# Zero-operand warm-up matmuls ahead of the first projection, and a re-ordering of the last head's softmax-like steps and output-projection tiles across ScalarE, VectorE and TensorE

A Trainium2 kernel in raw Bass, reviewed for correctness before it was run.

## The reference

~~~python
import math
import jax, jax.numpy as jnp
from jax import lax
import numpy as np
D_MODEL = 2048
BATCH = 1
SEQ = 512
DEPTH = 2
D_INNER_A = D_MODEL
SSD_HEAD_DIM = 64
SSD_HEADS = D_INNER_A // SSD_HEAD_DIM
SSD_GROUPS = 4
SSD_STATE = 128
SSD_CHUNK = 128
CONV_WIDTH = 4
CONV_DIM = D_INNER_A + 2 * SSD_GROUPS * SSD_STATE
D_INNER_B = D_MODEL
SGU_CHUNK = 128
SGU_GROUP_DIM = 128
SGU_GROUPS = D_INNER_B // SGU_GROUP_DIM
D_INNER_C = D_MODEL
SB_HEAD_DIM = 128
SB_HEADS = D_INNER_C // SB_HEAD_DIM
SB_BLOCK = 128
EVEN_IN = 2 * D_INNER_A + 2 * SSD_GROUPS * SSD_STATE + SSD_HEADS + 3 * D_INNER_B
ODD_IN = 4 * D_INNER_C
N_EVEN = (DEPTH + 1) // 2
N_ODD = DEPTH // 2
NORM_EPS = 1e-5
kernel_name = "hybrid_ssd_sgu_stickbreak_trunk"
def rms_norm(x, w, eps=NORM_EPS):
    xf = x.astype(jnp.float32)
    xf = xf * lax.rsqrt(jnp.mean(xf * xf, axis=-1, keepdims=True) + eps)
    return xf.astype(x.dtype) * w
def layer_norm(x, w, b, eps=NORM_EPS):
    xf = x.astype(jnp.float32)
    mu = jnp.mean(xf, axis=-1, keepdims=True)
    xc = xf - mu
    xf = xc * lax.rsqrt(jnp.mean(xc * xc, axis=-1, keepdims=True) + eps)
    return xf.astype(x.dtype) * w + b
def causal_depthwise_conv(x, w, b):
    c = x.shape[-1]
    k = w.shape[0]
    y = lax.conv_general_dilated(
        x, w[:, None, :], window_strides=(1,), padding=((k - 1, 0),),
        dimension_numbers=("NWC", "WIO", "NWC"), feature_group_count=c)
    return y + b
def ssd_scan(xs, dt, b_in, c_in, a_log, d_skip):
    bsz, s, _ = xs.shape
    nc, L = s // SSD_CHUNK, SSD_CHUNK
    G, R, P, N = SSD_GROUPS, SSD_HEADS // SSD_GROUPS, SSD_HEAD_DIM, SSD_STATE
    f32 = jnp.float32
    a = -jnp.exp(a_log.astype(f32))
    x_h = xs.reshape(bsz, s, SSD_HEADS, P).astype(f32)
    x_c = (x_h * dt[..., None]).reshape(bsz, nc, L, G, R, P)
    b_c = b_in.astype(f32).reshape(bsz, nc, L, G, N)
    c_c = c_in.astype(f32).reshape(bsz, nc, L, G, N)
    a_dt = (dt * a).reshape(bsz, nc, L, G, R)
    cs = jnp.cumsum(a_dt, axis=2)
    causal = jnp.tril(jnp.ones((L, L), dtype=bool))[None, None, :, :, None, None]
    seg = cs[:, :, :, None] - cs[:, :, None, :]
    decay = jnp.exp(jnp.where(causal, seg, -jnp.inf))
    scores = jnp.einsum("bclgn,bcsgn->bclsg", c_c, b_c)
    y_diag = jnp.einsum("bclsg,bclsgr,bcsgrp->bclgrp", scores, decay, x_c)
    end_decay = jnp.exp(cs[:, :, -1:] - cs)
    states = jnp.einsum("bclgn,bclgr,bclgrp->bcgrpn", b_c, end_decay, x_c)
    chunk_decay = jnp.exp(cs[:, :, -1])
    def step(h, inp):
        st, dec = inp
        return dec[..., None, None] * h + st, h
    h0 = jnp.zeros((bsz, G, R, P, N), f32)
    _, prev = lax.scan(step, h0, (jnp.moveaxis(states, 1, 0), jnp.moveaxis(chunk_decay, 1, 0)))
    prev = jnp.moveaxis(prev, 0, 1)
    y_off = jnp.einsum("bclgn,bcgrpn,bclgr->bclgrp", c_c, prev, jnp.exp(cs))
    y = (y_diag + y_off).reshape(bsz, s, SSD_HEADS, P) + x_h * d_skip.astype(f32)[:, None]
    return y.reshape(bsz, s, D_INNER_A).astype(xs.dtype)
def chunked_sgu(u, v, ln_w, ln_b, w_s, b_s):
    bsz, s, _ = u.shape
    nc = s // SGU_CHUNK
    u = jax.nn.gelu(u)
    v = layer_norm(jax.nn.gelu(v), ln_w, ln_b)
    v_c = v.reshape(bsz, nc, SGU_CHUNK, SGU_GROUPS, SGU_GROUP_DIM)
    w_causal = jnp.tril(w_s)
    mixed = jnp.einsum("gts,bcsgd->bctgd", w_causal, v_c) + b_s.T[:, :, None]
    return u * mixed.reshape(bsz, s, D_INNER_B)
def stick_breaking_attention(q, k, v):
    bsz, s, _, d = q.shape
    scale = d ** -0.5
    outs = []
    for blk in range(s // SB_BLOCK):
        q0, q1 = blk * SB_BLOCK, (blk + 1) * SB_BLOCK
        qb = q[:, q0:q1].astype(jnp.float32)
        kb = k[:, :q1].astype(jnp.float32)
        z = jnp.einsum("bthd,bshd->bhts", qb, kb) * scale
        mask = jnp.arange(q1)[None, :] < jnp.arange(q0, q1)[:, None]
        log_keep = jnp.where(mask, -jax.nn.softplus(z), 0.0)
        after = lax.cumsum(log_keep, axis=3, reverse=True) - log_keep
        w = jnp.where(mask, jnp.exp(jax.nn.log_sigmoid(z) + after), 0.0)
        outs.append(jnp.einsum("bhts,bshd->bthd", w.astype(v.dtype), v[:, :q1]))
    return jnp.concatenate(outs, axis=1)
def even_layer(h, w_in, conv_w, conv_b, dt_bias, a_log, d_skip, ssd_norm_w,
               sgu_ln_w, sgu_ln_b, sgu_w, sgu_b, w_out):
    proj = h @ w_in
    o1 = D_INNER_A
    o2 = o1 + CONV_DIM
    o3 = o2 + SSD_HEADS
    o4 = o3 + D_INNER_B
    o5 = o4 + D_INNER_B
    z_a, xbc, dt_raw, g_b, u_b, v_b = jnp.split(proj, [o1, o2, o3, o4, o5], axis=-1)
    xbc = jax.nn.silu(causal_depthwise_conv(xbc, conv_w, conv_b))
    xs, b_in, c_in = jnp.split(xbc, [D_INNER_A, D_INNER_A + SSD_GROUPS * SSD_STATE], axis=-1)
    dt = jax.nn.softplus(dt_raw.astype(jnp.float32) + dt_bias.astype(jnp.float32))
    y_a = ssd_scan(xs, dt, b_in, c_in, a_log, d_skip)
    y_a = rms_norm(y_a * jax.nn.silu(z_a), ssd_norm_w)
    y_b = chunked_sgu(u_b, v_b, sgu_ln_w, sgu_ln_b, sgu_w, sgu_b) * jax.nn.silu(g_b)
    return jnp.concatenate([y_a, y_b], axis=-1) @ w_out
def odd_layer(h, w_in, w_out):
    bsz, s, _ = h.shape
    q, k, v, g = jnp.split(h @ w_in, 4, axis=-1)
    shp = (bsz, s, SB_HEADS, SB_HEAD_DIM)
    y = stick_breaking_attention(q.reshape(shp), k.reshape(shp), v.reshape(shp))
    return (y.reshape(bsz, s, D_INNER_C) * jax.nn.silu(g)) @ w_out
def setup_inputs(seed: int = 0) -> dict:
    key = jax.random.key(seed)
    ks = jax.random.split(key, 20)
    f32 = jnp.float32
    nrm = lambda k, shp, sc: jax.random.normal(k, shp, f32) * sc
    dt = jnp.exp(jax.random.uniform(ks[5], (N_EVEN, SSD_HEADS), f32)
                 * (math.log(0.1) - math.log(0.001)) + math.log(0.001))
    return {
        "x": jax.random.normal(ks[0], (BATCH, SEQ, D_MODEL), f32),
        "norm_w": 1.0 + nrm(ks[1], (DEPTH, D_MODEL), 0.05),
        "final_norm_w": 1.0 + nrm(ks[2], (D_MODEL,), 0.05),
        "ev_w_in": nrm(ks[3], (N_EVEN, D_MODEL, EVEN_IN), D_MODEL ** -0.5),
        "ev_conv_w": nrm(ks[4], (N_EVEN, CONV_WIDTH, CONV_DIM), CONV_WIDTH ** -0.5),
        "ev_conv_b": nrm(ks[6], (N_EVEN, CONV_DIM), 0.02),
        "ev_dt_bias": dt + jnp.log(-jnp.expm1(-dt)),
        "ev_a_log": jnp.log(jax.random.uniform(ks[7], (N_EVEN, SSD_HEADS), f32, 1.0, 16.0)),
        "ev_d_skip": 1.0 + nrm(ks[8], (N_EVEN, SSD_HEADS), 0.1),
        "ev_ssd_norm_w": 1.0 + nrm(ks[9], (N_EVEN, D_INNER_A), 0.05),
        "ev_sgu_ln_w": 1.0 + nrm(ks[10], (N_EVEN, D_INNER_B), 0.05),
        "ev_sgu_ln_b": nrm(ks[11], (N_EVEN, D_INNER_B), 0.02),
        "ev_sgu_w": nrm(ks[12], (N_EVEN, SGU_GROUPS, SGU_CHUNK, SGU_CHUNK), SGU_CHUNK ** -0.5),
        "ev_sgu_b": 1.0 + nrm(ks[13], (N_EVEN, SGU_GROUPS, SGU_CHUNK), 0.1),
        "ev_w_out": nrm(ks[14], (N_EVEN, D_INNER_A + D_INNER_B, D_MODEL), (D_INNER_A + D_INNER_B) ** -0.5),
        "od_w_in": nrm(ks[15], (N_ODD, D_MODEL, ODD_IN), D_MODEL ** -0.5),
        "od_w_out": nrm(ks[16], (N_ODD, D_INNER_C, D_MODEL), D_INNER_C ** -0.5),
    }
def reference(x, norm_w, final_norm_w, ev_w_in, ev_conv_w, ev_conv_b, ev_dt_bias,
              ev_a_log, ev_d_skip, ev_ssd_norm_w, ev_sgu_ln_w, ev_sgu_ln_b,
              ev_sgu_w, ev_sgu_b, ev_w_out, od_w_in, od_w_out):
    h = x
    for layer in range(DEPTH):
        hn = rms_norm(h, norm_w[layer])
        i = layer // 2
        if layer % 2 == 0:
            delta = even_layer(hn, ev_w_in[i], ev_conv_w[i], ev_conv_b[i], ev_dt_bias[i],
                               ev_a_log[i], ev_d_skip[i], ev_ssd_norm_w[i], ev_sgu_ln_w[i],
                               ev_sgu_ln_b[i], ev_sgu_w[i], ev_sgu_b[i], ev_w_out[i])
        else:
            delta = odd_layer(hn, od_w_in[i], od_w_out[i])
        h = h + delta
    return rms_norm(h, final_norm_w)
_drawn_inputs = setup_inputs
def setup_inputs(seed=0):
    import zlib
    import numpy as np
    out = dict(_drawn_inputs(seed))
    spreads = {}
    factors = {'ev_conv_b': 3.199,
     'ev_sgu_ln_w': 7.038,
     'ev_sgu_ln_b': 27.805,
     'ev_ssd_norm_w': 2.742,
     'ev_sgu_b': 3.382}
    for name, (base, spread) in spreads.items():
        noise = np.random.default_rng([zlib.crc32(name.encode()), seed]).standard_normal(out[name].shape)
        drawn = base * np.exp(spread * noise) if base else spread * noise
        out[name] = __import__('jax').numpy.asarray(drawn.astype(out[name].dtype))
    for name, factor in factors.items():
        out[name] = (out[name] * factor).astype(out[name].dtype)
    return out
~~~

## The kernel before

This version passed the check below.

Parts that the change does not touch are left out, as marked.

~~~python
from contextlib import ExitStack
import numpy as np
import concourse.bass as bass
from concourse import mybir
P = 128
D = 2048
T = 512
KT = D // P
HK = KT // 2
NCH = T // P
HEADS_A, PD, GROUPS, NST = 32, 64, 4, 128
RH = HEADS_A // GROUPS
HEADS_C = 16
EPS = 1e-5
NCONV = 24
T_DT, T_B, T_C, T_X, T_Z, T_V, T_UG, T_OB, T_OA, T_AT, T_OO, T_END = (
    0, 1, 5, 9, 25, 41, 57, 89, 105, 121, 185, 201)
OUT_BY_POOL = (2, 5, 8, 11, 14)
X_PARTS = ((0, 1), (1, 4), (4, 8), (8, 12), (12, 16))
RING = 4
C_NW0, C_NW1, C_FNW, C_SSDW, C_CW, C_CB, C_D, C_DTB, C_ALOG, C_END = (
    0, 16, 32, 48, 64, 160, 184, 216, 217, 218)
def trunk(nc, xT, weights, table, shapes, sgu_wT, sgu_rows, out):
    F32, F32R = mybir.dt.float32, mybir.dt.float32r
    ALU, ACT = mybir.AluOpType, mybir.ActivationFunctionType
    ds = bass.ds
    z_dram = nc.dram_tensor("z_gate", (KT, P, T), F32, kind="Internal").ap()
    ya_dram = nc.dram_tensor("y_ssd", (KT, P, T), F32, kind="Internal").ap()
    v_dram = nc.dram_tensor("v_token_major", (KT, P, T), F32, kind="Internal").ap()
    cs_dram = nc.dram_tensor("cum_decay", (HEADS_A + RH, T), F32, kind="Internal").ap()
    ctx = ExitStack()
    with ctx:
        def sb(name, shape, dt=F32):
            return ctx.enter_context(nc.sbuf_tensor(name, shape, dt))
        def bank(name):
            return ctx.enter_context(nc.psum_tensor(name, [P, T], F32))
        def sem(name):
            return ctx.enter_context(nc.semaphore(name))
        w_raw = sb("w_raw", [P, RING, HK * P])
        w_hi = sb("w_hi", [P, RING, HK * P], F32R)
        w_lo = sb("w_lo", [P, RING, HK * P], F32R)
        a_hi = sb("a_hi", [P, KT, T], F32R)
        a_lo = sb("a_lo", [P, KT, T], F32R)
        big = sb("big", [P, KT, T])
        res = sb("res", [P, KT, T])
        work = sb("work", [P, 7900])
        def part(off, n):
            return work[:, off:off + n]
        ident, ones, causal, strict, negmask = (part(P * n, P) for n in range(5))
        tab = part(640, C_END)
        tok = part(860, 384).rearrange("p (q c h) -> p q c h", q=3, c=NCH)
        rstd = part(1244, T)
        ssum = part(1756, T)
        S0 = 2268
        def ws(off, n=T):
            return part(S0 + off, n)
        var_t, root_t, newt_t = ws(4096), ws(4608), ws(5120)
        cv = [ws(0), ws(512)]
        xs = [ws(1024), ws(1536)]
        dec = ws(0, 1024)
        ecs = ws(1024, 1024)
        x_st, xw, ysq = ws(2048), ws(2560), ws(3072)
        state = ws(3584)
        zya = ws(4096)
        smask = ws(4608, P)
        b_st, bt_st = ws(4736, P), ws(4864, P)
        vcv = ws(4992)
        csb = res[:, 12:14, :].rearrange("p a t -> p (a t)")
        stats = res[:, 14, 0:NCH * KT * 6].rearrange("p (c k s) -> p c k s", c=NCH, k=KT)
        def stats_flat(c, k):
            return res[:, 14, ds(k * 6 + c * KT * 6, 6)]
        end_decay = res[:, 14, 400:400 + RH]
        mv = res[:, 14, 384:392].rearrange("p (c s) -> p c s", c=NCH)
        vrs = res[:, 14, 392:400].rearrange("p (s c) -> p s c", s=2)
        vtok_st = res[:, 15, :]
        cu, cg, vst, mixt = ws(0), ws(512), [ws(1024), ws(1536)], ws(2048)
        sguw = [ws(2560, 512), ws(3072, 512)]
        hst = [ws(0), ws(512)]
        sq2 = [ws(1024), ws(1536)]
        ot = ws(2048)
        fvar, froot, frstd, fnewt = (part(S0 + 2560 + n * NCH, NCH) for n in range(4))
        q_t, k_t, v_t = ws(0), ws(512), ws(1024)
        v_new, v_cur = ws(1536), ws(2048)
        lsp, sc_t = ws(2560), ws(3072)
        w_t = ws(3584, 2048).rearrange("p (j t) -> p j t", j=NCH)
        dt_x, dt_e, dt_u, dt_l, dt_v, dt_a, dt_cs, dt_w, dt_m = (big[0:HEADS_A, n, :] for n in range(9))
        ea = work[0:HEADS_A, S0:S0 + 1]
        x_tok = big[:, :, :].rearrange("p k t -> p (k t)").rearrange("p (c f) -> p c f", c=NCH)
        b_tok = res[:, 8:12, :]
        acc = [bank("acc0"), bank("acc1")]
        p_tr, p_s0, p_s1, p_y, p_st, p_tv = (bank(n) for n in ("p_tr", "p_s0", "p_s1", "p_y", "p_st", "p_tv"))
        const_landed = sem("const_landed")
        shapes_landed = sem("shapes_landed")
        x_landed = [sem(f"x_landed{n}") for n in range(len(X_PARTS))]
        w_landed = [sem(f"w_landed{n}") for n in range(RING)]
        w_hi_ready = sem("w_hi_ready")
        w_ready = sem("w_ready")
        w_used = sem("w_used")
        a_hi_ready = sem("a_hi_ready")
        a_ready = sem("a_ready")
        evacuated = sem("evacuated")
        conv_done = sem("conv_done")
        act_done = sem("act_done")
        bc_stored = sem("bc_stored")
        tr_done = sem("tr_done")
        tr_free = sem("tr_free")
        dve_step, act_step, pool_step = sem("dve_step"), sem("act_step"), sem("pool_step")
        sq_ready = sem("sq_ready")
        sum_ready = sem("sum_ready")
        sum_done = sem("sum_done")
        var_ready = sem("var_ready")
        root_ready = sem("root_ready")
        dt_dve, dt_act = sem("dt_dve"), sem("dt_act")
        dt_ready = sem("dt_ready")
        cs_stored = sem("cs_stored")
        z_stored = [sem("z_stored0"), sem("z_stored1")]
        v_stored = sem("v_stored")
        cs_loaded, z_loaded, ya_stored = sem("cs_loaded"), sem("z_loaded"), sem("ya_stored")
        ecs_ready, end_ready, clamp_ready, dec_ready = (sem(n) for n in ("ecs_ready", "end_ready", "clamp_ready", "dec_ready"))
        bst_ready, x_ready, ce_ready, g_ready = (sem(n) for n in ("bst_ready", "x_ready", "ce_ready", "g_ready"))
        scores_done, y_done, states_done, y_gated = (sem(n) for n in ("scores_done", "y_done", "states_done", "y_gated"))
        state_ready = sem("state_ready")
        ysq_ready, ysq_added = sem("ysq_ready"), sem("ysq_added")
        stats_done = sem("stats_done")
        vtok_ready = sem("vtok_ready")
        ln_var, ln_root = sem("ln_var"), sem("ln_root")
        vst_loaded = [sem("vst_loaded0"), sem("vst_loaded1")]
        vnorm_ready = sem("vnorm_ready")
        mixin_ready, mix_done, yb_ready = sem("mixin_ready"), sem("mix_done"), sem("yb_ready")
        h_loaded = [sem("h_loaded0"), sem("h_loaded1")]
        h_ready = sem("h_ready")
        ya_loaded = [sem(f"ya_loaded{n}") for n in range(4)]
        hsq_ready, hsq_added = sem("hsq_ready"), sem("hsq_added")
        g_silu, vtr_done, vtr_copied, v_taken = (sem(n) for n in ("g_silu", "vtr_done", "vtr_copied", "v_taken"))
        z_done, l_ready, e_ready, w_soft = (sem(n) for n in ("z_done", "l_ready", "e_ready", "w_soft"))
        wtr_done, wtr_copied, pv_done, yo_ready = (sem(n) for n in ("wtr_done", "wtr_copied", "pv_done", "yo_ready"))
# ... lines 137 to 273 left out
        def _(act):
            A = nc.scalar.activation
# ... lines 276 to 294 left out
            def first_high_parts(src, scale_at, t):
                act.wait_ge(w_used, 2 * t[0] + 1)
                high_parts(src, scale_at, 0, HK)
                split(at(t, 2), (0,))
            for s in (ysq_ready, wtr_copied):
# ... lines 300 to 385 left out
            def u_and_g(tu, last=False):
# ... lines 387 to 390 left out
                if last:
                    act.wait_ge(yb_ready, HK)
                    first_high_parts(big, None, tg)
                else:
# ... lines 395 to 400 left out
            u_and_g((T_OB - 4, 0, None))
            u_and_g((T_OB - 2, 0, None), True)
            act.wait_ge(w_used, 2 * T_OB)
            act.wait_ge(yb_ready, KT - 1)
            high_parts(big, None, HK, KT - 1)
            act.wait_ge(yb_ready, KT)
            high_parts(big, None, KT - 1, KT)
# ... lines 408 to 417 left out
            for n in range(2, 4):
                act.wait_ge(ya_loaded[n], 16)
            high_parts(big, C_SSDW, HK, KT)
            split((T_OA + 1, 0, None), (1,))
            def square_h(par, f, ready, added):
# ... lines 423 to 436 left out
            act.wait_ge(w_used, 2 * T_AT)
            high_parts(res, C_NW1, HK, KT - 1)
            act.wait_ge(h_ready, 2 * KT)
            high_parts(res, C_NW1, KT - 1, KT)
            square_h(1, KT - 1, 2 * KT, KT - 2)
            split((T_AT + 1, 0, None), (1,))
            def softplus(j, h1):
                zb, n = (p_s1 if j == 1 else p_s0), (T if j == 2 else 3 * P)
                act.wait_ge(z_done, h1 * 3 + (j + 1))
# ... lines 446 to 464 left out
            def head(t, h, attend, slots=4):
                if attend:
                    nc.scalar.preload_act_table_set("natural_log_exp_and_others")
                for j in range(slots):
                    if attend and j < 3:
                        softplus(j, h - 1)
                    split(at(t, j + 2))
                    if attend and j < 3:
                        weigh(j, h - 1)
                    if j == 3:
                        silu_g(t, h)
                    if j == 0:
                        act.wait_ge(vtr_done, h + 1)
                        if attend:
                            act.wait_ge(v_taken, h)
                        A(v_new, p_tv[:, :], ACT.Copy).then_inc(vtr_copied, 1)
                    if attend and j < 3:
                        copy_weights(j, h - 1)
            root(3)
            head((T_AT, 0, None), 0, False)
            with act.Fori(1, HEADS_C - 1) as h:
                step.loop(h - 1, 7)
                head((T_AT, 4, h), h, True)
            step.end(HEADS_C - 2)
            last = HEADS_C - 1
            t = (T_AT + 4 * last, 0, None)
            head(t, last, True, 2)
            softplus(2, last - 1)
            split(at(t, 4))
            act.wait_ge(w_used, 2 * T_OO - 1)
            act.wait_ge(yo_ready, last)
            high_parts(big, None, 0, 4)
            weigh(2, last - 1)
            high_parts(big, None, 4, 6)
            copy_weights(2, last - 1)
            high_parts(big, None, 6, HK)
            split(at(t, 5), (0,))
            act.wait_ge(w_used, 2 * T_OO)
            high_parts(big, None, HK, last - 1)
            act.wait_ge(yo_ready, last + 1)
            high_parts(big, None, last - 1, last)
            split(at(t, 5), (1,))
            softplus(0, last)
            weigh(0, last)
            split(at(t, 6), (0,))
            copy_weights(0, last)
            softplus(1, last)
            weigh(1, last)
            copy_weights(1, last)
            softplus(2, last)
            weigh(2, last)
            copy_weights(2, last)
            silu_g(t, last)
            nc.scalar.preload_act_table_set("sqrt_and_others")
            act.wait_ge(yo_ready, HEADS_C + 1)
            high_parts(big, None, last, KT)
            split(at(t, 6), (1,))
            for f in range(KT):
                if f > 0:
                    split((T_OO + 2 + f, 0, None))
                square_h(f % 2, f, 2 * KT + f + 1, KT + f - 1)
                if f in OUT_BY_POOL:
                    A(res[:, f, :], res[:, f, :], ACT.Identity, scale=col(C_FNW, f)).then_inc(weighted, 1)
            act.wait_ge(fvar_ready, 1)
            A(froot, fvar, ACT.Sqrt).then_inc(froot_ready, 1)
            act.wait_ge(spread_done, 2)
            A(rstd, p_s0[:, :], ACT.Copy).then_inc(spread_copied, 1)
        @block.gpsimd
        def _(pool):
            TT = nc.gpsimd.tensor_tensor
            step = Steps(pool, pool_step)
            pool.wait_ge(shapes_landed, 16)
            for n in range(GROUPS):
                pool.wait_ge(act_done, T_B + n)
                nc.gpsimd.tensor_copy(res[:, n, :], xs[(T_B + n) % 2]).then_inc(bc_stored, 1)
            pool.wait_ge(sum_done, 1)
            nc.gpsimd.memset(ssum, 0.0).then_inc(ysq_added, 1)
            pool.wait_ge(act_done, T_Z - 1)
            pool.wait_ge(tr_free, T_Z - 4)
            for j in range(2):
                pool.wait_ge(z_stored[j], 16 * (KT // 2) + 16)
            def add_squares(c):
# ... lines 547 to 598 left out
            step(nc.gpsimd.memset(ssum, 0.0))
            pool.wait_ge(vtr_copied, 1)
            TT(v_cur, v_new, ones_row(T), ALU.mult).then_inc(v_taken, 1)
            with pool.Fori(1, HEADS_C) as h:
                pool.wait_ge(vtr_copied, h + 1)
                pool.wait_ge(pv_done, h + 1)
                TT(v_cur, v_new, ones_row(T), ALU.mult).then_inc(v_taken, 1)
# ... lines 606 to 613 left out
        @block.vector
        def _(dve):
            V = nc.vector
            step = Steps(dve, dve_step)
            def split(t, halves=(0, 1)):
                for h in halves:
                    if t[0] >= T_END:
                        break
                    s = slot(t, h)
                    dve.wait_ge(w_hi_ready, lin(t, 2, h + 1))
                    V.tensor_tensor(w_lo[:, s, :], w_raw[:, s, :], w_hi[:, s, :].bitcast(F32),
                                    ALU.subtract).then_inc(w_ready, 1)
            def low_parts(src, scale_at, n, first, end):
                for k in range(first, end):
                    dve.wait_ge(a_hi_ready, n * KT + k + 1)
                    hi = a_hi[:, k, :].bitcast(F32)
                    if scale_at is None:
                        V.tensor_tensor(a_lo[:, k, :], src[:, k, :], hi, ALU.subtract).then_inc(a_ready, 1)
                    else:
                        V.scalar_tensor_tensor(a_lo[:, k, :], src[:, k, :], col(scale_at, k), hi,
                                               ALU.mult, ALU.subtract).then_inc(a_ready, 1)
            def first_low_parts(src, scale_at, n, t):
                dve.wait_ge(w_used, 2 * t[0] + 1)
                low_parts(src, scale_at, n, 0, HK)
                split(at(t, 2), (0,))
            def inverse_root(n):
                dve.wait_ge(sum_done, n)
                V.tensor_scalar(var_t, p_st[:, :], 1.0 / D, EPS, ALU.mult, ALU.add).then_inc(var_ready, 1)
                dve.wait_ge(root_ready, n)
                step(V.reciprocal(rstd, root_t))
                step(V.tensor_tensor(newt_t, rstd, rstd, ALU.mult))
                step(V.tensor_tensor(newt_t, newt_t, var_t, ALU.mult))
                step(V.tensor_scalar(newt_t, newt_t, -0.5, 1.5, ALU.mult, ALU.add))
                step(V.tensor_tensor(rstd, rstd, newt_t, ALU.mult))
            def evacuate(t, dst):
                dve.wait_ge(w_used, lin(t, 2, 2))
                V.tensor_tensor(dst, bank_of(t)[:, :], rstd, ALU.mult).then_inc(evacuated, 1)
            for s in (state_ready, e_ready, yo_ready, g_ready, y_gated, stats_done):
                dve.sem_inc(s, 1)
            dve.wait_ge(const_landed, 16)
            for n, (first, end) in enumerate(X_PARTS):
                low_parts(big, C_NW0, 0, first, end)
                if n < 2:
                    split((0, 0, None), (n,))
            split((1, 0, None))
            dve.wait_ge(sq_ready, 2)
            step(V.tensor_tensor(ssum, big[:, 0, :], big[:, 1, :], ALU.add))
            for k in range(2, KT):
                dve.wait_ge(sq_ready, k + 1)
                ins = V.tensor_tensor(ssum, ssum, big[:, k, :], ALU.add)
                if k < KT - 1:
                    step(ins)
                else:
                    ins.then_inc(sum_ready, 1)
            split((2, 0, None))
            inverse_root(1)
            split((3, 0, None))
            dve.wait_ge(w_used, 2)
            V.tensor_tensor(dt_x, acc[0][0:HEADS_A, :], rstd[0:HEADS_A, :], ALU.mult).then_inc(evacuated, 1)
            def conv(t, n, waits):
                j = t[0] % 2
                evacuate(t, cv[j])
                dve.wait_ge(evacuated, lin(t, 1, 1))
                for s, value in waits:
                    dve.wait_ge(s, value)
                step(V.tensor_scalar(xs[j], cv[j], cw(n, 3), cb(n), ALU.mult, ALU.add))
                for d in (1, 2, 3):
                    ins = V.scalar_tensor_tensor(xs[j][:, d:T], cv[j][:, 0:T - d], cw(n, 3 - d), xs[j][:, d:T],
                                                 ALU.mult, ALU.add)
                    if d < 3:
                        step(ins)
                    else:
                        ins.then_inc(conv_done, 1)
            def cw(n, tap):
                return tab[:, C_CW + 4 * n + tap:C_CW + 4 * n + tap + 1] if isinstance(n, int) else tab[:, ds(n * 4 + (C_CW + tap), 1)]
            def cb(n):
                return col(C_CB, n)
            def dt_and_decays():
                dve.wait_ge(evacuated, 1)
# ... lines 693 to 742 left out
            with dve.Fori(0, GROUPS) as g:
                step.loop(g, 10)
                for c in range(NCH):
# ... lines 746 to 774 left out
                    if c < NCH - 1:
                        dve.wait_ge(states_done, g * 3 + (c + 2))
                        if c == 0:
                            V.tensor_copy(state, p_st[:, :]).then_inc(state_ready, 1)
                        else:
                            dve.wait_ge(end_ready, k + 1)
                            step(V.tensor_tensor(state3, state3, end3, ALU.mult))
                            V.tensor_tensor(state, state, p_st[:, :], ALU.add).then_inc(state_ready, 1)
            step.end(GROUPS)
            dve.wait_ge(cs_loaded, 16 * KT + 16)
# ... lines 785 to 816 left out
            mixed_tile(0, KT // 2 - 1, (T_OB - 4, 0, None))
            mixed_tile(1, KT // 2 - 1, (T_OB - 2, 0, None), True)
            dve.wait_ge(yb_ready, KT)
            low_parts(big, None, 1, HK, KT)
            split((T_OB + 1, 0, None), (1,))
            inverse_root(2)
# ... lines 823 to 836 left out
            first_sum(1, KT // 2 - 1, (T_OA - 1, 0, None))
            low_parts(big, C_SSDW, 2, HK, KT)
            split((T_OA + 1, 0, None), (1,))
            def second_sum(j, i, t):
# ... lines 841 to 853 left out
            dve.wait_ge(h_ready, 2 * KT)
            low_parts(res, C_NW1, 3, HK, KT)
            split((T_AT + 1, 0, None), (1,))
            inverse_root(3)
            def soft(j, h1):
                zb, n = (p_s1 if j == 1 else p_s0), (T if j == 2 else 3 * P)
                blocks = [(0, P), (P, 3 * P)] if j == 0 else [(0, n)]
# ... lines 861 to 873 left out
                    else:
                        ins.then_inc(e_ready, 1)
            def gate(h1):
                dve.wait_ge(pv_done, h1 + 2)
                dve.wait_ge(g_silu, h1 + 1)
                V.tensor_tensor(tile_of(big, h1), p_y[:, :], tile_of(big, h1), ALU.mult).then_inc(yo_ready, 1)
            def take_q_k(tj, j, h, attend):
                if attend:
                    dve.wait_ge(z_done, h * 3)
                dve.wait_ge(w_used, lin(tj, 2, 2))
                V.scalar_tensor_tensor(q_t if j == 2 else k_t, acc[tj[0] % 2][:, :], P ** -0.5 if j == 2 else 1.0, rstd,
                                       ALU.mult, ALU.mult).then_inc(evacuated, 1)
            def head(t, h, attend, slots=4):
                for j in range(slots):
                    tj = at(t, j)
                    split(at(tj, 2))
                    if j == 0:
                        if attend:
                            dve.wait_ge(vtr_done, h)
                        evacuate(tj, v_t)
                    elif j == 1:
                        evacuate(tj, tile_of(big, h))
                    else:
                        take_q_k(tj, j, h, attend)
                    if attend:
                        soft(j, h - 1) if j < 3 else gate(h - 1)
            head((T_AT, 0, None), 0, False)
            with dve.Fori(1, HEADS_C - 1) as h:
                step.loop(h - 1, 15)
                head((T_AT, 4, h), h, True)
            step.end(HEADS_C - 2)
            last = HEADS_C - 1
            t = (T_AT + 4 * last, 0, None)
            head(t, last, True, 3)
            low_parts(big, None, 4, 0, HK)
            take_q_k(at(t, 3), 3, last, True)
            split(at(t, 5), (0,))
            gate(last - 1)
            low_parts(big, None, 4, HK, last)
            split(at(t, 5), (1,))
            soft(0, last)
            split(at(t, 6), (0,))
            soft(1, last)
            soft(2, last)
            gate(last)
            dve.wait_ge(yo_ready, HEADS_C + 1)
            low_parts(big, None, 4, last, KT)
            split(at(t, 6), (1,))
            for f in range(KT):
                t = (T_OO + f, 0, None)
                if f > 0:
                    split(at(t, 2))
                dve.wait_ge(w_used, lin(t, 2, 2))
                V.tensor_tensor(res[:, f, :], res[:, f, :], bank_of(t)[:, :], ALU.add).then_inc(h_ready, 1)
                dve.wait_ge(h_ready, 2 * KT + f + 1)
                dve.sem_inc(evacuated, 1)
            dve.wait_ge(fsum_done, 1)
            step(V.tensor_scalar(fvar, p_st[:, 0:NCH], 1.0 / D, EPS, ALU.mult, ALU.add))
            dve.wait_ge(fsum_done, 2)
            V.scalar_tensor_tensor(fvar, p_tv[:, 0:NCH], 1.0 / D, fvar, ALU.mult, ALU.add).then_inc(fvar_ready, 1)
            dve.wait_ge(froot_ready, 1)
            step(V.reciprocal(frstd, froot))
            step(V.tensor_tensor(fnewt, fvar, frstd, ALU.mult))
            step(V.scalar_tensor_tensor(fnewt, fnewt, -0.5, frstd, ALU.mult, ALU.mult))
            V.scalar_tensor_tensor(frstd, fnewt, 1.5, frstd, ALU.add, ALU.mult).then_inc(frstd_ready, 1)
            dve.wait_ge(spread_done, 1)
            for f in range(KT):
                if f not in OUT_BY_POOL:
                    V.scalar_tensor_tensor(res[:, f, :], res[:, f, :], col(C_FNW, f), p_y[:, :], ALU.mult, ALU.mult).then_inc(out_dve, 1)
        @block.tensor
        def _(pe):
            M = nc.tensor.matmul
            def products(t, k, first_of=None, behind=None):
                out_t, s, cols = bank_of(t), slot(t, k // HK), slice(k % HK * P, (k % HK + 1) * P)
                if first_of is not None:
                    pe.wait_ge(a_ready, first_of * KT + k + 1)
                ins = M(out_t[:, :], w_hi[:, s, cols], a_hi[:, k, :], start=(k == 0), stop=False)
                if behind is not None:
                    ins.then_inc(behind, 1)
                M(out_t[:, :], w_hi[:, s, cols], a_lo[:, k, :], start=False, stop=False)
                return M(out_t[:, :], w_lo[:, s, cols], a_hi[:, k, :], start=False, stop=(k == KT - 1))
            def project(t, first_of=None):
                if t[0] in (T_B + 3, T_C):
                    pe.wait_ge(evacuated, t[0] - 3)
                elif t[0] > 3:
                    pe.wait_ge(evacuated, lin(t, 1, -1))
                for h in range(2):
                    pe.wait_ge(w_ready, lin(t, 2, h + 1))
                    for kk in range(HK):
                        ins = products(t, h * HK + kk, first_of)
                    ins.then_inc(w_used, 1)
            def sum_squares():
                M(p_st[:, :], ones, ssum, start=True, stop=True).then_inc(sum_done, 1)
            def transposes(src, ordinal):
                if not (isinstance(ordinal, int) and ordinal == 0):
                    pe.wait_ge(tr_free, ordinal)
                for c in range(NCH):
                    ins = nc.tensor.transpose(p_tr[:, c * P:(c + 1) * P], src[:, c * P:(c + 1) * P], ident)
                ins.then_inc(tr_done, 1)
            for s in (scores_done, states_done, y_done, wtr_done, pv_done):
                pe.sem_inc(s, 1)
            project((0, 0, None), 0)
            project((1, 0, None))
            pe.wait_ge(sum_ready, 1)
            pe.wait_ge(shapes_landed, 16)
            sum_squares()
            project((T_B + 1, 0, None))
            for n in range(GROUPS):
                t = (T_B + n, 0, None)
                project(at(t, 2))
                pe.wait_ge(act_done, t[0])
                transposes(xs[t[0] % 2], n)
            for n in range(2, GROUPS + 1):
                project((T_C + n, 0, None))
            pe.wait_ge(dt_ready, 2)
            pe.wait_ge(tr_free, GROUPS)
            for q, src in enumerate((dt_cs, dt_v, dt_w)):
                for c in range(NCH):
                    o = (q * NCH + c) * HEADS_A
                    ins = nc.tensor.transpose(p_tr[:, o:o + HEADS_A], src[:, c * P:(c + 1) * P], ident[0:HEADS_A, 0:HEADS_A])
            ins.then_inc(tr_done, 1)
            with pe.Fori(0, KT // 2) as i:
                for j in range(2):
                    t = (T_X + j, 2, i)
                    project(at(t, 1))
                    pe.wait_ge(act_done, lin(t))
                    transposes(xs[(T_X + j) % 2], lin(t, 1, -4))
            with pe.Fori(0, KT // 2) as i:
                for j in range(2):
                    project((T_Z + j + 1, 2, i))
            with pe.Fori(0, GROUPS) as g:
                for c in range(NCH):
                    t = (T_V + c, NCH, g)
                    k = lin((c, NCH, g))
                    pe.wait_ge(bst_ready, k * 2 + 1)
                    pe.wait_ge(g_ready, k + 1)
                    M(p_s0[:, 0:P], b_st, tile_of(res, g + GROUPS)[:, c * P:(c + 1) * P], start=True, stop=True).then_inc(scores_done, 1)
                    project(at(t, 1))
                    pe.wait_ge(act_done, lin(t))
                    for q in range(NCH):
                        ins = nc.tensor.transpose(p_tr[:, q * P:(q + 1) * P], vcv[:, q * P:(q + 1) * P], ident)
# ... lines 1015 to 1021 left out
                    for j in range(NCH):
                        cols = slice(j * P, (j + 1) * P)
                        pair = [(2 * j + a, p_y[PD * a:PD * (a + 1), cols]) for a in range(2)]
                        for r, o in pair:
                            ins = M(o, x_st[:, r * PD:(r + 1) * PD], dec[:, r * P:(r + 1) * P], start=True,
                                    stop=(c == 0), skip_group_check=True)
                        if c:
                            for r, o in pair:
                                ins = M(o, state[:, r * PD:(r + 1) * PD], ecs[:, r * P:(r + 1) * P], start=False,
                                        stop=True, skip_group_check=True)
                    ins.then_inc(y_done, 1)
                    if c < NCH - 1:
                        pe.wait_ge(bst_ready, k * 2 + 2)
                        pe.wait_ge(x_ready, k * 2 + 2)
                        pe.wait_ge(state_ready, g * 3 + (c + 1))
                        M(p_st[:, :], bt_st, xw, start=True, stop=True).then_inc(states_done, 1)
            def mix(n, i, tu):
                pe.wait_ge(mixin_ready, i * 4 + (2 * n + 2))
                pe.wait_ge(evacuated, lin(tu, 1, 1))
                for c in range(NCH):
                    cols = slice(c * P, (c + 1) * P)
                    ins = M(p_y[:, cols], vst[n][:, cols], sguw[n][:, 0:P], start=True, stop=True)
                ins.then_inc(mix_done, 1)
            with pe.Fori(0, KT // 2 - 1) as i:
# ... lines 1046 to 1071 left out
            def scores(j, h1):
# ... lines 1073 to 1076 left out
                for b in ((0, 1), (2,), (3,))[j]:
                    n = (b + 1) * P
                    ins = M(zb[:, at_col:at_col + n], q_t[:, b * P:n], k_t[:, 0:n], start=True, stop=True)
                    at_col += n
                ins.then_inc(z_done, 1)
# ... lines 1082 to 1091 left out
                for j in range(NCH):
                    ins = M(p_y[:, j * P:T], v_cur[:, j * P:(j + 1) * P], w_t[:, j, j * P:T], start=(j == 0), stop=(j == NCH - 1))
                ins.then_inc(pv_done, 1)
            def head(t, h, attend, ahead=4):
                for j in range(4):
                    if attend and j < 3:
                        scores(j, h - 1)
                    if j < ahead:
                        project(at(t, j + 1))
                    if attend:
                        turn_weights(j, h - 1) if j < 3 else attend_values(h - 1)
                    if j == 0:
                        pe.wait_ge(evacuated, lin(t, 1, 1))
                        if attend:
                            pe.wait_ge(vtr_copied, h)
                        for c in range(NCH):
                            ins = nc.tensor.transpose(p_tv[:, c * P:(c + 1) * P], v_t[:, c * P:(c + 1) * P], ident)
                        ins.then_inc(vtr_done, 1)
            head((T_AT, 0, None), 0, False)
            with pe.Fori(1, HEADS_C - 1) as h:
                head((T_AT, 4, h), h, True)
            last = HEADS_C - 1
            head((T_AT + 4 * last, 0, None), last, True, 3)
            t0, t1, t2 = ((T_OO + f, 0, None) for f in range(3))
            def part_of(t, first, end, first_of):
                pe.wait_ge(w_ready, lin(t, 2, 1 + first // HK))
                for k in range(first, end):
                    ins = products(t, k, first_of)
                return ins
            pe.wait_ge(evacuated, T_OO - 1)
            part_of(t0, 0, HK, 4).then_inc(w_used, 1)
            scores(0, last)
            part_of(t0, HK, last, 4)
            turn_weights(0, last)
            scores(1, last)
            part_of(t1, 0, HK, None)
            turn_weights(1, last)
            scores(2, last)
            part_of(t1, HK, last, None)
            turn_weights(2, last)
            attend_values(last)
            pe.wait_ge(vtr_copied, HEADS_C)
            part_of(t2, 0, HK, None)
            products(t0, last, 4).then_inc(w_used, 1)
            products(t1, last, None, w_used).then_inc(w_used, 1)
            pe.wait_ge(w_ready, lin(t2, 2, 2))
            products(t2, HK, None, w_used)
            part_of(t2, HK + 1, KT, None).then_inc(w_used, 1)
            for f in range(3, KT):
                project((T_OO + f, 0, None))
            pe.wait_ge(hsq_added, 2 * KT - 1)
            for dst, src in ((p_st, ssum), (p_tv, sq2[(KT - 1) % 2])):
                for c in range(NCH):
                    ins = M(dst[:, c:c + 1], src[:, c * P:(c + 1) * P], ones[:, 0:1], start=True, stop=True)
                ins.then_inc(fsum_done, 1)
                if src is ssum:
                    pe.wait_ge(hsq_ready, 2 * KT)
            pe.wait_ge(frstd_ready, 1)
            for dst in (p_y, p_s0):
                for c in range(NCH):
                    ins = M(dst[:, c * P:(c + 1) * P], frstd[:, c:c + 1].to_broadcast([P, P]), ident, start=True, stop=True)
                ins.then_inc(spread_done, 1)
def _tiles(w):
    n = w.shape[1] // P
    return w.reshape(2, HK, P, n, P).transpose(3, 0, 2, 1, 4).reshape(2 * n, P, HK * P)
def _per_feature(v):
    return v.reshape(-1, P).T
def kernel(**inputs):
    import concourse.bacc as bacc
    from concourse.bass_utils import run_bass_kernel_spmd
    a = {k: np.asarray(v) for k, v in inputs.items()}
    f32 = np.float32
    w_in = a["ev_w_in"][0]
    z, x, b, c, dt, g, u, v = np.split(w_in, np.cumsum([D, D, 512, 512, HEADS_A, D, D]), axis=1)
    ug = np.stack([u.reshape(D, KT, P), g.reshape(D, KT, P)], axis=2).reshape(D, 2 * D)
    padded = np.concatenate([dt, np.zeros((D, P - HEADS_A), f32)], axis=1)
    w_out = a["ev_w_out"][0]
    q, k, vv, gg = (m.reshape(D, KT, P) for m in np.split(a["od_w_in"][0], 4, axis=1))
    heads = np.stack([vv, gg, q, k], axis=2).reshape(D, 4 * D)
    weights = np.concatenate([_tiles(m) for m in (padded, b, c, x, z, v, ug, w_out[D:], w_out[:D], heads,
                                                  a["od_w_out"][0])])
    order = np.concatenate([np.arange(D, D + 1024), np.arange(D)])
    cw = a["ev_conv_w"][0][:, order].reshape(4, NCONV, P).transpose(2, 1, 0).reshape(P, 4 * NCONV)
    table = np.zeros((P, C_END), f32)
    table[:, C_NW0:C_NW1] = _per_feature(a["norm_w"][0])
    table[:, C_NW1:C_FNW] = _per_feature(a["norm_w"][1])
# ... lines 1178 to 1195 left out
    args = {n: nc.dram_tensor(n, m.shape, mybir.dt.float32, kind="ExternalInput").ap() for n, m in arrays.items()}
    out = nc.dram_tensor("out", (KT, P, T), mybir.dt.float32, kind="ExternalOutput").ap()
# ... lines 1198 to 1201 left out
~~~

## The change

TensorE gets four throwaway fp32 matmuls on a zeroed scratch region while it would otherwise wait for the first weights and activations, so that its clock has begun to warm up before the first projection. At the tail of the attention layer, the last head's first softplus and sum steps move ahead of a weight split on ScalarE and VectorE, since the head is on the critical path and that split is needed only later. PLACEHOLDER No result is meant to change.

~~~diff
--- before.py
+++ after.py
@@ -53,8 +53,9 @@
         ssum = part(1756, T)
         S0 = 2268
         def ws(off, n=T):
             return part(S0 + off, n)
+        zeros = ws(2048)
         var_t, root_t, newt_t = ws(4096), ws(4608), ws(5120)
         cv = [ws(0), ws(512)]
         xs = [ws(1024), ws(1536)]
         dec = ws(0, 1024)
@@ -89,8 +90,9 @@
         b_tok = res[:, 8:12, :]
         acc = [bank("acc0"), bank("acc1")]
         p_tr, p_s0, p_s1, p_y, p_st, p_tv = (bank(n) for n in ("p_tr", "p_s0", "p_s1", "p_y", "p_st", "p_tv"))
         const_landed = sem("const_landed")
+        zeros_ready = sem("zeros_ready")
         shapes_landed = sem("shapes_landed")
         x_landed = [sem(f"x_landed{n}") for n in range(len(X_PARTS))]
         w_landed = [sem(f"w_landed{n}") for n in range(RING)]
         w_hi_ready = sem("w_hi_ready")
@@ -502,10 +504,10 @@
             act.wait_ge(w_used, 2 * T_OO)
             high_parts(big, None, HK, last - 1)
             act.wait_ge(yo_ready, last + 1)
             high_parts(big, None, last - 1, last)
+            softplus(0, last)
             split(at(t, 5), (1,))
-            softplus(0, last)
             weigh(0, last)
             split(at(t, 6), (0,))
             copy_weights(0, last)
             softplus(1, last)
@@ -649,8 +651,9 @@
                 dve.wait_ge(w_used, lin(t, 2, 2))
                 V.tensor_tensor(dst, bank_of(t)[:, :], rstd, ALU.mult).then_inc(evacuated, 1)
             for s in (state_ready, e_ready, yo_ready, g_ready, y_gated, stats_done):
                 dve.sem_inc(s, 1)
+            V.memset(zeros, 0.0).then_inc(zeros_ready, 1)
             dve.wait_ge(const_landed, 16)
             for n, (first, end) in enumerate(X_PARTS):
                 low_parts(big, C_NW0, 0, first, end)
                 if n < 2:
@@ -909,10 +912,10 @@
             take_q_k(at(t, 3), 3, last, True)
             split(at(t, 5), (0,))
             gate(last - 1)
             low_parts(big, None, 4, HK, last)
+            soft(0, last)
             split(at(t, 5), (1,))
-            soft(0, last)
             split(at(t, 6), (0,))
             soft(1, last)
             soft(2, last)
             gate(last)
@@ -971,8 +974,11 @@
                     ins = nc.tensor.transpose(p_tr[:, c * P:(c + 1) * P], src[:, c * P:(c + 1) * P], ident)
                 ins.then_inc(tr_done, 1)
             for s in (scores_done, states_done, y_done, wtr_done, pv_done):
                 pe.sem_inc(s, 1)
+            pe.wait_ge(zeros_ready, 1)
+            for _ in range(4):
+                M(p_st[:, :], zeros[:, 0:P], zeros, start=True, stop=True)
             project((0, 0, None), 0)
             project((1, 0, None))
             pe.wait_ge(sum_ready, 1)
             pe.wait_ge(shapes_landed, 16)
@@ -1127,12 +1133,14 @@
             part_of(t1, 0, HK, None)
             turn_weights(1, last)
             scores(2, last)
             part_of(t1, HK, last, None)
+            pe.wait_ge(vtr_copied, HEADS_C)
+            part_of(t2, 0, 2, None)
             turn_weights(2, last)
+            part_of(t2, 2, 4, None)
             attend_values(last)
-            pe.wait_ge(vtr_copied, HEADS_C)
-            part_of(t2, 0, HK, None)
+            part_of(t2, 4, HK, None)
             products(t0, last, 4).then_inc(w_used, 1)
             products(t1, last, None, w_used).then_inc(w_used, 1)
             pe.wait_ge(w_ready, lin(t2, 2, 2))
             products(t2, HK, None, w_used)
~~~

## The check

The check is the build for the chip, then a run in the instruction-level simulator with its race detector on. The run must end, and the outputs must be finite and agree with the reference within bounds. The ways it can end:

A. it passes
B. a data race: two accesses to the same memory (SBUF, PSUM or DRAM) that nothing orders, a PSUM bank conflict among them
C. a semaphore race: a wait that different increments can meet, or an increment or clear that is not ordered with a wait and can change what the wait sees
D. deadlock or hang: instructions wait on each other for ever, whether the build finds the cycle, the simulator stops, or the run times out
E. NaN or inf turns up in an output or on the way
F. wrong values: finite, but they differ from the reference by more than the check allows
G. a read of memory that was never written or still holds another tile's data, or an access out of bounds
H. the build refuses the kernel: no space, an operand or instruction that the hardware rules do not allow, or a check of the builder such as low-precision accumulation
I. the chip stops the program with an error

## The review, before the run

Some helper bodies are not shown (`bank_of`, `scores`, `turn_weights`, ScalarE's `split`). Where they matter, their behaviour is inferred from the visible waits.

**Scratch `zeros = ws(2048)`.** It covers columns 2048..2559 past S0, the same bytes as `x_st`, `mixt`, `ot` and `v_cur`. The early phase uses `cv` and `xs` (0..2047) and `var_t/root_t/newt_t` (4096 up). Constants sit below column 860 of `work`, and the first activations are in `big`. So nothing visible uses this range before `x_st`.
- RAW: `V.memset(zeros, 0.0).then_inc(zeros_ready, 1)` fills all 128 x 512 words, and PE waits `zeros_ready >= 1`. There is one increment and one wait, outside any loop. The memset precedes `const_landed` and depends on nothing.
- Later overwrite: VectorE passes `sum_done >= 1` in `inverse_root(1)`, and Pool waits for it directly. ScalarE follows through `var_ready`. PE raises `sum_done` after the warm-ups, so every compute engine is ordered behind those reads before `x_st` is written. The early `pe.sem_inc(y_done, 1)` comes ahead of the warm-ups and is not that edge.

**Warm-up output in `p_st`.** Four fp32 [128 x 512] matmuls with `start=True, stop=True` fill exactly one bank.
- They have the same operand types and shape as `sum_squares`, which already builds.
- The repeated writes come from one in-order engine. The Trainium skill's PSUM page says matmuls complete in program order.
- `sum_squares` restarts the bank. The first reader, `inverse_root(1)`, waits for `sum_done`.
- Tiles 2 and 3 use extra banks, but tile 2's cannot be `p_st`: tile 2 runs right after `sum_squares` without a wait for the VectorE read.

**ScalarE and VectorE tail order.** T_OO = 185, so half-tiles 370.. are in play.
- PE reaches `scores(0, last)` after `part_of(t0, 0, HK, 4)`, which needs `w_ready >= 371` and the first eight low parts. Both come before the moved lines.
- ScalarE `softplus(0, last)` needs only `z_done`. VectorE `soft(0, last)` then needs ScalarE's result, and `weigh(0, last)` needs VectorE's.
- ScalarE does `softplus(0, last)` and VectorE does `soft(0, last)` before `split(at(t, 5), (1,))`. ScalarE's split precedes `weigh`, and VectorE's follows `soft`, so there is no cycle.
- The delayed half is number 373 and gives `w_ready = 374`. On TensorE its waiter is `part_of(t1, HK, last, None)`, which comes after `turn_weights(1, last)`.
- `softplus(0, last)` reuses its scratch after `weigh(2, last - 1)` and `copy_weights(2, last - 1)`. The move crosses only a weight split, which touches `w_raw`, `w_hi` and `w_lo`.
- `Steps` counts follow program order, and the moved lines are outside the loops.

**PE tail order.**
- `part_of(t2, 0, 2, None)` waits for `w_ready >= 375`. That is VectorE's `split(at(t, 6), (0,))`, placed before `soft(1, last)`.
- Its ScalarE half needs the slot of half 370 to be free. That slot is released at `w_used = 371`, after t0's first half. It does not need `turn_weights(2, last)`.
- The calls (0,2), (2,4), (4,8) cover k = 0..7 once. `first // HK` is 0 each time, so the wait is right, and only k = 0 has `start=True`.
- `a_ready` for k < 15 was awaited through t0.
- The `vtr_copied >= 16` wait moved up with the first write. Taking t2's bank as `p_tv`, its last reader is ScalarE's copy to `v_new` in `head(t, last, True, 2)`, long done.
- Transposes go to `p_tr`, scores to `p_s0/p_s1`, values to `p_y`. The open t0, t1 and t2 sums hold three other banks.
- `w_used` is unchanged: t0 reaches 372, t1 raises it to 374, t2 to 376. The `behind` increments still follow all of each first half.

**Numerics and build.** The arithmetic per output is the same, no SBUF is added, and there is one more semaphore out of roughly a hundred. The loop variable `_` is local.

**Least trusted place.** The warm-ups rewrite `p_st` back to back with no wait and alias `x_st`. Both are closed by PE order and `sum_done`.

Chances: A 93%, B 3%, C 0.5%, D 1.5%, E 0.3%, F 0.5%, G 0.5%, H 0.6%, I 0.1%.

Forecast: A.

## The result

The version passed the check.

## Which parts matter

Each of these was run through the same check:

- the change without its part at lines 653 to 653 (from `dve.wait_ge(const_landed, 16)`) of the kernel before: deadlocked ("DeadlockException: Deadlock detected! / simulate(): machine quiescent with 35 timeline(s) still parked — deadlock: /   core 0 I-1947: parked on SemWait { wait: SyncWait { sync_type: semaphore, id: 119, ant_name: Some("act_done"), wait_mode: sem_ge_imm, wait_value: Some(1), wait_reg: None }, receive_overhead_ns: 35 }")
- the change without its part at lines 975 to 1134 (from `project((0, 0, None), 0)`) of the kernel before: passed the check

## Why

**Warm-up operand.** VectorE runs `V.memset(zeros, 0.0).then_inc(zeros_ready, 1)`. TensorE stands at `pe.wait_ge(zeros_ready, 1)` before it reads `zeros`. That is one increment against one wait, outside any loop, and the memset sits ahead of `dve.wait_ge(const_landed, 16)`, so nothing can hold it back.

The run without the memset shows that this increment is the only thing that releases TensorE. In code order the wait comes before `project((0, 0, None), 0)`, so no projection starts and `w_used` never rises. VectorE's convolution of tile 1 comes later and would need `w_used >= 4`. The printed line names a wait for `act_done >= 1`. It fits Pool's `pool.wait_ge(act_done, T_B + n)` with n = 0, which is far downstream. The message prints neither the engine nor the `zeros_ready` wait.

**Warm-up memory used again.** `zeros = ws(2048)` has the same bytes as `x_st`. TensorE raises `sum_done` in `sum_squares()`, after the warm-ups. VectorE waits for it in `inverse_root(1)`, and Pool has its own `pool.wait_ge(sum_done, 1)`. A range that ScalarE or VectorE writes before that point, such as `ssum`, into which VectorE adds the squares before it raises `sum_ready`, would need an edge of its own.

**Warm-up output.** The four matmuls fill `p_st`, raise no semaphore and are followed by `M(p_st[:, :], ones, ssum, start=True, stop=True)`, which begins the sum afresh. Calling `sum_squares()` as the warm-up instead would have raised `sum_done` early and let VectorE read `p_st` too soon (not run).

**ScalarE and VectorE order.** The moved split is of half-tile 373 (tile 186, second half) and brings `w_ready` to 374. On TensorE its waiter is `part_of(t1, HK, last, None)`, since 2 * 186 + 2 = 374. TensorE gets there after `turn_weights(1, last)`. What `part_of(t0, 0, HK, 4)` needs ahead of the first score step, `w_ready >= 371` and the first eight low parts, stands earlier in both queues; the waits inside `scores` are not printed. ScalarE still does its split before `weigh(0, last)`, and VectorE does its own after `soft(0, last)`, so neither half of the split waits for something behind it. The run without the two TensorE parts kept these moves and passed, so they also hold with the old TensorE order.

**Third output tile.** `part_of(t2, 0, 2, None)` waits for `w_ready >= 375`. VectorE gives that in `split(at(t, 6), (0,))`, before `soft(1, last)`. Half-tile 374 takes the ring slot of 370, which `w_used = 371` releases after the first half of t0. So nothing it needs lies behind `turn_weights(2, last)` or `attend_values(last)`.

The second half is different. VectorE runs `split(at(t, 6), (1,))` after `dve.wait_ge(yo_ready, HEADS_C + 1)`. `gate(last)` supplies that value, and it waits for `pv_done` from `attend_values(last)`. Had any k of 8 or more been moved ahead of `attend_values(last)` together with its wait for `w_ready >= 376`, TensorE would have waited for a split that waits for TensorE; without that wait it would have read weights that were not yet split (neither was run).

The pieces (0,2), (2,4) and (4,8) cover k = 0..7 once, and only k = 0 has `start`. `w_used` keeps its count: 371, 372, 374, 376. The `behind` increment in `products(t2, HK, None, w_used)` still follows all of t2's first half.

**Not settled.** The bodies of `bank_of`, `turn_weights` and ScalarE's `split` are not printed, so that t2's bank is `p_tv` is inferred. Whether the moved `pe.wait_ge(vtr_copied, HEADS_C)` is needed was not tried: by then `w_ready` already follows that copy in ScalarE's order. The ScalarE and VectorE moves were not taken out separately, and no run shows a gain in time.

## On a chip

Whether four zero matmuls warm the clock is open: the Trainium skill's page on TensorE puts the window at about 3.4 µs of sustained activity and has it run freely, so the gain depends on where the kernel start falls in it. Nothing shown measures this version on a chip.

## The review in hindsight

The forecast was right. Two steps decided it. The first was following the `zeros` reads to `sum_done` and from there to each engine that could write the range again: "so every compute engine is ordered behind those reads before `x_st` is written".

The second was working out the ring slot of the early t2 work: "That slot is released at `w_used = 371`, after t0's first half." This separates the half of t2 that may run before `attend_values(last)` from the half that may not. Counting `w_ready` 374 against `part_of(t1, HK, last, None)` closed the ScalarE and VectorE moves in the same way.

The review marked what it inferred about the bank of t2 and the bodies that are left out. The run without the memset agrees with its reading that one increment meets one wait.

## What to carry to other kernels

When a warm-up or filler is added, check that the signal its wait needs is raised on a path that waits for nothing behind it. Without the memset here the whole kernel stopped, and the line that was printed named a wait for another semaphore, `act_done`, not `zeros_ready`. So search a deadlock upstream of the wait that the tool happens to print.
